# A change to a kernel

A Trainium2 kernel in Tile. Each change is traced through the code before it is run; then its result is given, and at the end why.

## The inputs

From the reference program:

~~~python
D_MODEL = 1024
BATCH = 1
SEQ = 1024
DEPTH = 1
EPS = 1e-6
A_WIDTH = 768
A_GROUPS = 4
A_GROUP_DIM = A_WIDTH // A_GROUPS
CHUNK = 128
B_PATTERNS = ((128, 1), (512, 4), (2048, 16))
B_GROUPS = len(B_PATTERNS)
B_HEADS_PER_GROUP = 4
B_HEADS = B_GROUPS * B_HEADS_PER_GROUP
B_HEAD_DIM = 64
B_QKV_WIDTH = B_HEADS * B_HEAD_DIM
B_OUT_WIDTH = B_HEADS_PER_GROUP * B_HEAD_DIM
BLOCK = 128
MEM_LEN = 256
M_HEADS = 4
M_HEAD_DIM = 128
M_WIDTH = M_HEADS * M_HEAD_DIM
N_BRANCHES = 3
REL_BUCKETS = 32
REL_MAX_DISTANCE = 2048
IN_SIZES = (A_WIDTH, A_WIDTH, A_WIDTH,
            B_QKV_WIDTH, B_QKV_WIDTH, B_QKV_WIDTH, B_OUT_WIDTH,
            M_WIDTH, M_WIDTH,
            N_BRANCHES * D_MODEL)
IN_TOTAL = sum(IN_SIZES)
_first_inputs = first_inputs
_narrow_inputs = first_inputs
SSM_GROUP = 16
SSM_GROUPS = D_MODEL // 64
SSM_WIDTH = SSM_GROUPS * SSM_GROUP
SSM_STATE = 64
DIFF_HEADS = D_MODEL // 256
DIFF_HEAD_DIM = 64
SWA_Q_HEADS = D_MODEL // 256
WINDOW = 128
def setup_inputs(seed=0):
    out = dict(first_inputs(seed))
    for name, value in second_inputs(seed + 1).items():
        if name != "x":
            out[name + "_2"] = value
    return out
def setup_inputs(seed=0):
    import zlib
    import numpy as np
    out = dict(_drawn_inputs(seed))
    spreads = {}
    factors = {'norm_gain_2': 4.228,
     'ssm_lam_re_2': 64.0,
     'ssm_lam_im_2': 13.908,
     'ssm_log_step_2': 4.008,
     'ssm_b_re_2': 3.707,
     'ssm_b_im_2': 34.595,
     'ssm_c_re_2': 3.7,
     'ssm_c_im_2': 30.508,
     'ssm_d_2': 3.159,
     'glu_w_2': 3.814,
     'glu_b_2': 8.0,
     'diff_subln_2': 8.0,
     'swa_sinks_2': 64.0}
    for name, (base, spread) in spreads.items():
        noise = np.random.default_rng([zlib.crc32(name.encode()), seed]).standard_normal(out[name].shape)
        drawn = base * np.exp(spread * noise) if base else spread * noise
        out[name] = __import__('jax').numpy.asarray(drawn.astype(out[name].dtype))
    for name, factor in factors.items():
        out[name] = (out[name] * factor).astype(out[name].dtype)
    return out
~~~

## The kernel

This version passes the check below. Parts that the changes do not touch are left out, as marked.

~~~python
import heapq
import math
from contextlib import ExitStack
import concourse.bass as bass
import concourse.tile as tile
from concourse import mybir
import concourse._compat as _compat
def _quiet(msg, *args, **kwargs):
    pass
_compat.warn_once_per_call_stack = _quiet
_compat.log.warn_once_per_call_stack = _quiet
F32 = mybir.dt.float32
F32R = mybir.dt.float32r
AF = mybir.ActivationFunctionType
OP = mybir.AluOpType
AX = mybir.AxisListType
PSUM = bass.MemoryType.PSUM
DRAM = bass.MemoryType.DRAM
P = 128
S = 1024
D = 1024
EPS = 1e-6
# ... lines 23 to 29 left out
class Ev:
    __slots__ = ("t",)
    def __init__(self, t=None):
        self.t = t
class Res:
# ... lines 35 to 38 left out
    def take(self, n):
# ... lines 40 to 46 stand in the diff
        out.append(f"{gen.gi_code.co_name}:{gen.gi_frame.f_lineno}")
        if gen.gi_code.co_name == "acq":
            out.append(gen.gi_frame.f_locals["res"])
        gen = gen.gi_yieldfrom
    return "/".join(out)
class Sched:
    def __init__(self):
        self.clk = {"PE": 0.0, "ACT": 0.0, "DVE": 0.0, "POOL": 0.0, "DMA": 0.0, "HW": 0.0}
# ... lines 55 to 57 left out
        self.cur = None
    def spawn(self, gen, prio, name=""):
        t = Task()
        t.gen, t.prio, t.seq, t.wait, t.name = gen, prio, self.n, None, name
        t.t = self.cur.t if self.cur is not None else 0.0
        t.te, t.eng = t.t, None
        t.done = Ev()
        self.n += 1
        self.tasks.append(t)
        return t.done
    def op(self, eng, cost):
        c = self.cur
        start = max(self.clk[eng], (c.te if eng == "PE" else c.te + 0.06) if c.eng == eng else c.t)
        self.clk[eng] = c.te = start + cost
        c.t = c.te + LAT[eng]
        c.eng = eng
# ... lines 74 to 81 left out
    def run(self):
        while any(not t.name.startswith("w_") for t in self.tasks):
# ... lines 84 to 95 left out
            if isinstance(best.wait, Ev) and best.wait.t > best.t:
# ... lines 97 to 105 left out
TABLES = {AF.Exp: "e", AF.Tanh: "eg", AF.Gelu: "g", AF.Sin: "s"}
class Eng:
    def __init__(self, sched, name, eng):
        self.s, self.name, self.eng = sched, name, eng
    def __getattr__(self, fn):
        real = getattr(self.eng, fn)
# ... lines 112 to 139 stand in the diff
class Kern:
    def __init__(self, tc, I, out, dbg=None):
        self.tc, self.nc, self.I, self.out, self.dbg = tc, tc.nc, I, out, dbg
        s = self.s = Sched()
        nc = self.nc
        self.A = Eng(s, "ACT", nc.scalar)
        self.V = Eng(s, "DVE", nc.vector)
        self.G = Eng(s, "POOL", nc.gpsimd)
        self.R = {"t4": Res(20), "t2": Res(6), "t1": Res(4), "mm": Res(3), "x": Res(5),
                  "raw": Res(3), "whl": Res(4), "st": Res(4), "dp": Res(0), "wp": Res(0)}
        self.nm = 0
# ... lines 151 to 154 left out
    def acq(self, res, n=1):
        r = self.R[res]
        while len(r.free) < n:
            yield lambda: len(r.free) >= n
        t = r.take(n)
        c = self.s.cur
        if t > c.t:
            c.t = t
            c.eng = None
            yield
    def rel(self, res, n=1):
        t = self.s.cur.t
        for _ in range(n):
            heapq.heappush(self.R[res].free, t)
# ... lines 169 to 171 left out
    def t4(self, dt=F32, n="t4"):
        return self.t4p.tile([P, 1024], dt, name=self._name(n), tag="t4")
    def t2(self, dt=F32, n="t2", w=512):
        return self.t2p.tile([P, w], dt, name=self._name(n), tag="t2")
    def t1(self, dt=F32, n="t1"):
        return self.t1p.tile([P, 264], dt, name=self._name(n), tag="t1")
    def ps(self, tag):
        return self.psp[tag].tile([P, 512], F32, name=self._name("ps" + tag), tag=tag)
    def pso(self):
        return self.ps("x")[:, 0:256]
    def small(self, n, name):
        return self.smp.tile([P, n], F32, name=self._name(name), tag=f"sm{n}", bufs={16: 4, 20: 3}.get(n, 6))
    def mm(self, out, lhsT, rhs, start, stop):
# ... lines 185 to 198 stand in the diff
        clk = self.s.clk
        if c.eng != "DMA":
            c.te = c.t
        clk["HW"] = max(clk["HW"], c.te) + 0.47
        clk["DMA"] = max(clk["DMA"], clk["HW"] + 0.7) + kb / 352.0
        c.t = max(c.t, clk["DMA"] + 0.95)
        c.eng = "DMA"
    def hilo(self, hi, lo, src):
# ... lines 207 to 213 left out
        self.dma(dst, bass.AP(tensor=src_ap.tensor, offset=src_ap.offset + off, ap=[[0, P], [1, n]]), 64)
# ... lines 215 to 237 left out
    def w_conv(self):
        for w in self.wq:
            for g in w.grans:
# ... lines 241 to 243 left out
                hi = self.wp.tile([P, 1024], F32R, name=self._name("whi"), tag="whi")
                lo = self.wp.tile([P, 1024], F32R, name=self._name("wlo"), tag="wlo")
# ... lines 246 to 253 left out
    def unitA(self, w, xh, xl, tsl, deps, cont, prio, kdeps=None):
# ... lines 255 to 257 left out
        ps = self.ps("mm")[:, :256]
# ... lines 259 to 278 left out
                    pss.append(self.ps("mm")[:, :256])
# ... lines 280 to 297 left out
        ps = self.ps("mm")
# ... lines 299 to 315 left out
    def norm_rows(self, src, h, wrow, brow=None):
        ss = self.small(4, "nss")
        self.A.activation(h, src, AF.Square, accum_out=ss[:, 0:1])
# ... lines 319 to 326 left out
    def transpose_hilo(self, h, dst):
        for half in range(2):
            yield from self.acq("x")
            ps = self.ps("x")
            for j in range(4):
                k = half * 4 + j
# ... lines 333 to 335 left out
            oh, ol = dst(half)
            yield from self.hilo(oh, ol, psv)
            self.rel("x")
# ... lines 339 to 346 stand in the diff
        yield
        self.V.tensor_reduce(st[:, 0:nh], v, axis=AX.X, op=OP.add)
        if mul is None:
# ... lines 350 to 352 left out
        self.rstd_pow(st[:, 8:8 + nh], st[:, 4:4 + nh])
# ... lines 354 to 359 stand in the diff
        qn = yield from self.headnorm(ps, nh, hd, eps_add, mul)
        yield from self.acq("x")
        pst = self.ps("x")
        for j in range(2):
            self.tr(pst[:, j * P:(j + 1) * P], qn[:, j * P:(j + 1) * P])
        pv = pst[:, 0:256].rearrange("p (h t) -> p h t", h=2)
# ... lines 366 to 372 stand in the diff
        tc, nc, I = self.tc, self.nc, self.I
        with ExitStack() as ctx:
# ... lines 375 to 378 left out
            self.wp = ctx.enter_context(tc.tile_pool(name="w", bufs=4))
            self.t4p = ctx.enter_context(tc.tile_pool(name="t4", bufs=20))
            self.t2p = ctx.enter_context(tc.tile_pool(name="t2", bufs=6))
            self.t1p = ctx.enter_context(tc.tile_pool(name="t1", bufs=4))
            self.psp = {}
            for tag, n in (("mm", 3), ("x", 5)):
                self.psp[tag] = ctx.enter_context(tc.tile_pool(name="ps" + tag, bufs=n, space=PSUM))
            self.dp = ctx.enter_context(tc.tile_pool(name="dram", bufs=1, space=DRAM))
# ... lines 387 to 392 left out
    def plan(self):
        I = self.I
# ... lines 395 to 420 left out
        for th in range(2):
# ... lines 422 to 448 left out
    def main(self, upto):
        tc, nc, I, s = self.tc, self.nc, self.I, self.s
# ... lines 451 to 453 left out
        self.G.affine_select(self.ident, self.ident, pattern=[[1, P]], base=0, channel_multiplier=-1,
                             compare_op=OP.not_equal, fill=1.0)
# ... lines 456 to 469 left out
    def x_norm(self):
        I, s = self.I, self.s
# ... lines 472 to 474 left out
        evs = []
        def one(b):
# ... lines 477 to 534 left out
    def dense_b(self):
        I, s = self.I, self.s
        self.og_d = [self.dp.tile([S, 264], F32, name=f"og{g}_d") for g in range(3)]
        self.bias_ev = [Ev() for _ in range(3)]
# ... lines 539 to 544 stand in the diff
            grp.k_ev, grp.v_ev = [Ev() for _ in range(8)], [Ev() for _ in range(8)]
            grp.kalloc, grp.valloc, grp.balloc = [Ev(), Ev()], Ev(), Ev()
# ... lines 547 to 564 left out
    def bias_prep(self):
        yield self.x_started
        I = self.I
# ... lines 568 to 581 left out
        rel = oht[0:32, 400:412]
        self.dma(rel, I["rel_bias"], 2)
        yield
        row = self.t2()[0:4, 0:384]
        for g in range(3):
# ... lines 587 to 598 left out
            self.dma(rep_d[g], bass.AP(tensor=rb_d.tensor, offset=rb_d[g].offset, ap=[[384, 4], [0, P], [1, 384]]), 768)
# ... lines 600 to 602 left out
    def b_alloc(self, grp):
        g = grp.g
# ... lines 605 to 615 stand in the diff
        grp.bias = self.t4(F32, "bias").rearrange("p (h k) -> p h k", h=4)
        nk = 256 if g < 2 else P
        self.dma(grp.bias[:, :, :nk], bass.AP(tensor=self.rep_d.tensor, offset=self.rep_d[g].offset + 127,
                                              ap=[[383, P], [384 * P, 4], [1, nk]]))
        grp.balloc.t = self.s.cur.t
    def k_evac(self, grp, b, ps):
        half = b // 4
        yield grp.kalloc[half]
        pst, qn = yield from self.headnorm_T(ps, 4, 64, 0, 1.0 / 64, True)
        if b == 0:
            yield self.wqk_ev
        kT = qn[:, 0:256].rearrange("p (r t) -> p r t", r=2)
        self.A.activation(kT, pst, AF.Copy, scale=self.bwqk[:, 2:3])
# ... lines 629 to 645 stand in the diff
        self.A.activation(grp.V[b // 4][:, b % 4, :], ps, AF.Copy)
        self.rel("mm")
        grp.v_ev[b].t = self.s.cur.t
# ... lines 649 to 661 stand in the diff
            c0, blks = ((b - 1) * P, [b - 1, b]) if b else (0, [0])
        elif g == 1:
            c0, blks = (b // 2) * 256, ([b - 1, b] if b % 2 else [b])
        else:
            c0, blks = (b // 2) * 256, [b]
        yield grp.balloc
        yield from self.acq("t4", 2)
        sc = self.t4(F32, "sc").rearrange("p (h k) -> p h k", h=4)
        PT = self.t4(F32, "PT").rearrange("p (h k q) -> p h k q", h=4, k=2)
        yield from self.acq("t1")
        rows = self.t1(F32, "rows")
# ... lines 673 to 710 stand in the diff
            h = 2 * pr + s
            bt = grp.bias[:, h, 256 - n:256] if g < 2 else grp.bias[:, h, 0:P]
            self.V.tensor_tensor_reduce(out=sc[:, h, :n], in0=psS[:, s, u0:u0 + n], in1=bt, scale=1.0, scalar=LOW,
                                        op0=OP.add, op1=OP.max, accum_out=m[:, s:s + 1])
        self.rel("x")
        self.V.tensor_scalar(rows[:, 256 + 2 * pr:258 + 2 * pr], m, -1.0, None, op0=OP.mult)
        yield
        for s in range(2):
            h = 2 * pr + s
            self.A.activation(sc[:, h, :n], sc[:, h, :n], AF.Exp, bias=rows[:, 256 + h:257 + h],
                              accum_out=rows[:, 260 + h:261 + h])
# ... lines 722 to 758 left out
    def combine_all(self):
        evs = []
# ... lines 761 to 777 left out
    def combine_b(self, b, before):
        V, A = self.V, self.A
# ... lines 780 to 790 left out
        nm = c[:, 0:4]
# ... lines 792 to 804 left out
        V.tensor_scalar(den, den, 0.5, None, op0=OP.mult)
# ... lines 806 to 817 left out
        pst = self.ps("x")
# ... lines 819 to 827 left out
        I, V, A, cp = self.I, self.V, self.A, self.cp
# ... lines 829 to 835 left out
        self.G.affine_select(wsn, wsn, pattern=[[0, 4], [-1, P]], base=0, channel_multiplier=1, compare_op=OP.is_ge,
                             fill=0.0)
        yield
        yield from self.acq("x")
        ps = self.ps("x")
# ... lines 841 to 852 left out
        ps = self.ps("x")
# ... lines 854 to 866 left out
        ps = self.ps("x")
# ... lines 868 to 886 left out
        I, s = self.I, self.s
# ... lines 888 to 906 left out
        left = [24]
# ... lines 908 to 981 left out
        V = self.V
# ... lines 983 to 1000 left out
        ps = self.ps("x")
# ... lines 1002 to 1011 left out
        cp, I = self.cp, self.I
# ... lines 1013 to 1017 left out
        ps = self.ps("x")
# ... lines 1019 to 1026 left out
        yh, yl, done = [None] * n, [None] * n, [Ev() for _ in range(n)]
# ... lines 1028 to 1087 left out
        I, s = self.I, self.s
# ... lines 1089 to 1111 left out
        I, s = self.I, self.s
# ... lines 1113 to 1176 left out
        V, A, s = self.V, self.A, self.s
        pst = yield from self.headnorm_T(ps, 2, P, P * EPS, None)
# ... lines 1179 to 1188 left out
        psS = self.ps("x").rearrange("p (s k) -> p s k", s=2)
# ... lines 1190 to 1196 left out
        pr = self.t2(F32, "mpr").rearrange("p (s k) -> p s k", s=2)
# ... lines 1198 to 1251 left out
        I, V, A, cp = self.I, self.V, self.A, self.cp
# ... lines 1253 to 1258 left out
        rows = mt[0:40, 0:P]
# ... lines 1260 to 1264 left out
        ps = self.ps("x")
# ... lines 1266 to 1275 left out
        V.tensor_scalar(c, c, 0.5, None, op0=OP.mult)
# ... lines 1277 to 1324 left out
        V = self.V
# ... lines 1326 to 1334 left out
    def ssm_prep(self):
        I, V, A, G = self.I, self.V, self.A, self.G
        dp = self.dp
# ... lines 1338 to 1346 left out
        t2 = ta[:, 504:792].rearrange("p (c n) -> p c n", c=2)
# ... lines 1348 to 1369 left out
        mag, ang, kk, r, t0, t1 = new(), new(), new(), new(), new(), new()
# ... lines 1371 to 1377 left out
        V.tensor_scalar(kk, kk, MAGIC, None, op0=OP.add)
        V.tensor_scalar(kk, kk, MAGIC, None, op0=OP.subtract)
# ... lines 1380 to 1402 left out
        V.tensor_scalar(am1, abr, 1.0, None, op0=OP.subtract)
# ... lines 1404 to 1426 left out
        self.s.cur.t = t
# ... lines 1428 to 1449 left out
        for pr in range(8):
# ... lines 1451 to 1499 left out
        hi, lo, m_ev = {}, {}, [[Ev() for _ in range(8)] for _ in range(2)]
# ... lines 1501 to 1526 left out
    def out_proj_1(self):
        I, s, V, A = self.I, self.s, self.V, self.A
# ... lines 1529 to 1533 left out
        hi, lo, m_ev, xs, x_ev, xload = self.o1
        left = [4] * 8
        for th in range(2):
# ... lines 1537 to 1559 left out
    def finish_1(self, b, x2):
        A, V, s = self.A, self.V, self.s
# ... lines 1562 to 1564 left out
        s.cur.t = t
# ... lines 1566 to 1568 left out
        A.activation(junk, x2, AF.Square, accum_out=ss[:, 0:1])
# ... lines 1570 to 1574 left out
        evs = []
        def one(half):
# ... lines 1577 to 1585 left out
            for j in range(4):
                k = half * 4 + j
                A.activation(h[:, j * P:(j + 1) * P], ps[:, j * P:(j + 1) * P], AF.Identity,
                             scale=self.modc[:, 1, k:k + 1], bias=self.modc[:, 0, k:k + 1])
# ... lines 1590 to 1595 left out
        for half in range(2):
# ... lines 1597 to 1601 left out
    def block2(self, upto):
        I, s, V, A = self.I, self.s, self.V, self.A
        hh, hl = self.hk()
        self.y_d = [self.dp.tile([P, S], F32, name=f"y{k}_d") for k in range(6)]
        self.y_ev = [Ev() for _ in range(6)]
        if self.dbg is not None:
            for e in self.h_ev:
# ... lines 1609 to 1615 stand in the diff
            if h < 3:
# ... lines 1617 to 1620 left out
        if self.dbg is not None:
# ... lines 1622 to 1634 left out
        self.s.cur.t = t
        self.rel("t4")
    def dense_u(self):
# ... lines 1638 to 1640 left out
        U = [self.t4(F32, "U").rearrange("p (g k h) -> p g k h", g=8, k=8) for _ in range(2)]
        left = [8]
        done = Ev()
        w = self.w["u"]
        for j in range(8):
            def cont(ps, j=j):
                for i in range(2):
                    self.A.activation(U[i][:, :, 7 - j, :], ps[:, i * P:(i + 1) * P].rearrange("p (g h) -> p g h", g=8),
                                      AF.Copy)
                self.rel("mm")
                left[0] -= 1
                if left[0] == 0:
                    done.t = s.cur.t
                yield
            yield from self.unitA(w, hh, hl, slice(j, j + 8 * 127 + 1, 8), self.h_ev if j == 0 else [], cont, 20)
# ... lines 1656 to 1662 stand in the diff
        yield self.ssmp_ev
# ... lines 1664 to 1677 left out
        def win(pr):
            yield from self.acq("t1")
            wi = self.t1(F32, "wi")[:, 0:256].rearrange("p (c t) -> p c t", c=2)
            self.dma(wi, self.Win_d[:, pr], 128)
            yield
            yield from self.acq("x")
            ps = self.ps("x")[:, 0:256].rearrange("p (c t) -> p c t", c=2)
            for sx in range(2):
                for c in range(2):
                    self.mm(ps[sx * 64:(sx + 1) * 64, c, :], wi[:, c, sx * 64:(sx + 1) * 64],
                            UT[pr // 4][:, 2 * (pr % 4) + sx, :], True, True)
            self.rel("t1")
            yield
# ... lines 1691 to 1697 stand in the diff
        yield from self.acq("t2", 4)
        WoZ = []
        for i in range(2):
            z = self.t2(F32, "WoZ").rearrange("p (s c q) -> p s c q", s=2, c=2)
            G.memset(z, 0.0)
            WoZ.append(z)
        Yg = [self.t4(F32, "Yg").rearrange("p (g c) -> p g c", g=8) for _ in range(2)]
        for q in range(4):
# ... lines 1706 to 1716 left out
            for g4 in range(4):
                g = q * 4 + g4
                pr, sx = g // 2, g % 2
# ... lines 1720 to 1760 left out
        V.tensor_scalar(gb, gb, 0.5, None, op0=OP.mult)
# ... lines 1762 to 1764 left out
        V = self.V
# ... lines 1766 to 1797 left out
    def dense_glu(self):
        V, A, s = self.V, self.A, self.s
        yield self.glu_ev
        w = self.w["glu"]
        evs = []
        for e in range(2):
            left, left_ev = [2], [Ev()]
# ... lines 1805 to 1834 left out
    def diff_prep(self):
        I, V, A = self.I, self.V, self.A
# ... lines 1837 to 1857 left out
        self.lam_ev.t = self.s.cur.t
    def diff_alloc(self, H):
        h = H.h
        if h == 1:
            yield lambda: H.prev.left < 8
# ... lines 1863 to 1881 stand in the diff
        hh, hl = self.hk()
# ... lines 1883 to 1885 left out
        H = Grp()
# ... lines 1887 to 1893 stand in the diff
        s.spawn(self.diff_alloc(H), 25, "diff_alloc")
# ... lines 1895 to 1900 left out
        def units_k(th):
            tsl = slice(th * 512, (th + 1) * 512)
            def cont(ps):
# ... lines 1904 to 1913 stand in the diff
            for e in self.h_ev[4 * th:4 * th + 4]:
                yield e
            yield from self.unitB(wk, slice(0, P), hh, hl, tsl, [], cont, 20)
            if th:
                wk.done()
        def units_q(th):
# ... lines 1920 to 1934 stand in the diff
            yield from self.unitB(wq, slice(0, P), hh, hl, tsl, [], cont, 20)
            if th:
                wq.done()
        def units_v(bs):
            for b in bs:
                def cont(ps, b=b):
                    A.activation(H.V[b // 4][:, b % 4, :], ps, AF.Copy)
# ... lines 1942 to 1964 left out
        prev = []
        for i in range(8):
            prev.append(s.spawn(self.diff_block(H, i, prev[i - 2:i - 1] if i >= 2 else []), 22, "diff"))
    def diff_block(self, H, i, before):
        s, V, A = self.s, self.V, self.A
        h, n, th = H.h, (i + 1) * P, i // 4
# ... lines 1971 to 1973 left out
        yield H.k_ev[0]
# ... lines 1975 to 1983 stand in the diff
        def stream(sx):
            sc = pr[sx]
            for ch in range(nch):
                c0 = ch * 512
                wd = min(512, n - c0)
# ... lines 1989 to 2016 stand in the diff
        V.tensor_scalar(cf, st[:, 6:7], r[:, 1:2], self.lam[:, 3:4], op0=OP.mult, op1=OP.mult)
# ... lines 2018 to 2021 left out
        def trs(k0, nk):
# ... lines 2023 to 2028 left out
            PT = self.t2(F32, "dPT")
            A.activation(PT[:, :nk * P], pt[:, :nk * P], AF.Copy)
            self.rel("x")
            return PT
        parts = []
        for k0 in range(0, i + 1, 4):
# ... lines 2035 to 2041 stand in the diff
        yield from self.acq("x")
        psO = self.ps("x")[:, 0:P]
        for k0, nk, PT in parts:
            for k in range(nk):
                b = k0 + k
                self.mm(psO, PT[:, k * P:(k + 1) * P], H.V[b // 4][:, b % 4, (h % 2) * P:(h % 2 + 1) * P], b == 0, b == i)
# ... lines 2048 to 2055 left out
        A.activation(junk, o, AF.Square, accum_out=st[:, 11:12])
# ... lines 2057 to 2072 left out
        H.left -= 1
# ... lines 2074 to 2084 stand in the diff
        yield from self.acq("t4")
        H.z = self.t4(F32, "zd")
        w = self.w[("zd", H.h)]
        for th in range(2):
            tsl = slice(th * 512, (th + 1) * 512)
            yield from self.unitB(w, slice(0, P), hh, hl, tsl, [], self.z_evac(H.z[:, tsl], H.z_ev[th]), 20)
# ... lines 2091 to 2098 stand in the diff
        W_.valloc.t = self.s.cur.t
        yield from self.acq("t4", 1)
        W_.bias = self.t4(F32, "wbias").rearrange("p (h k) -> p h k", h=4)
        W_.sink = self.cp.tile([P, 4], F32, name="sink")
        self.bcast_row(W_.sink, I["swa_sinks_2"], 4)
        d = W_.bias[:, 3]
        G.iota(d, pattern=[[-1, 256]], base=P, channel_multiplier=1, allow_small_or_imprecise_dtypes=True)
        G.affine_select(d, d, pattern=[[-1, 256]], base=P, channel_multiplier=1, compare_op=OP.is_ge, fill=1e32)
        G.affine_select(d, d, pattern=[[1, 256]], base=-1, channel_multiplier=-1, compare_op=OP.is_ge, fill=1e32)
# ... lines 2108 to 2110 left out
        W_.balloc.t = self.s.cur.t
        for th in range(2):
# ... lines 2113 to 2115 left out
    def dense_swa(self, H3):
        s, V, A = self.s, self.V, self.A
        hh, hl = self.hk()
        W_ = Grp()
        W_.kalloc, W_.valloc, W_.balloc, W_.qalloc, W_.Q = Ev(), Ev(), Ev(), [Ev(), Ev()], {}
        W_.k_ev, W_.v_ev, W_.q_ev = [Ev(), Ev()], [Ev(), Ev()], [[Ev(), Ev()], [Ev(), Ev()]]
        W_.left = [4, 4]
        s.spawn(self.swa_alloc(W_), 25, "swa_alloc")
        w = self.w["wk"]
        for th in range(2):
            tsl = slice(th * 512, (th + 1) * 512)
            def cont(ps, th=th, tsl=tsl):
# ... lines 2128 to 2140 stand in the diff
            yield from self.unitB(w, slice(0, P), hh, hl, tsl, [], cont, 20)
        w.done()
        w = self.w["wv"]
        for th in range(2):
# ... lines 2145 to 2167 left out
        for th in range(2):
            tsl = slice(th * 512, (th + 1) * 512)
            for j in range(2):
                def cont(ps, th=th, j=j):
                    yield W_.qalloc[th]
# ... lines 2173 to 2181 stand in the diff
                    W_.q_ev[th][j].t = s.cur.t
                yield from self.unitB(wq[j], slice(0, P), hh, hl, tsl, [], cont, 20)
                if th:
                    wq[j].done()
        prev = []
        for b in range(8):
            prev.append(s.spawn(self.swa_block(W_, b, prev[b - 2:b - 1] if b >= 2 else []), 22, "swa"))
        wz = [self.w[("zw", j)] for j in range(2)]
        for th in range(2):
# ... lines 2191 to 2205 left out
    def swa_block(self, W_, b, before):
        s, V, A = self.s, self.V, self.A
        th = b // 4
        for e in before:
            yield e
        blks = [b - 1, b] if b else [0]
        nb = len(blks)
        c0, n = blks[0] * P, nb * P
# ... lines 2214 to 2223 left out
        sc = self.t4(F32, "wsc").rearrange("p (h k) -> p h k", h=4)
        PT = [self.t2(F32, "wPT").rearrange("p (h k q) -> p h k q", h=2, k=2) for _ in range(2)]
        st = self.small(20, "wst")
        def pair(kv):
# ... lines 2228 to 2236 stand in the diff
                V.tensor_tensor_reduce(out=sc[:, h, :n], in0=psS[:, sx, :n], in1=W_.bias[:, h, 256 - n:256], scale=1.0,
                                       scalar=W_.sink[:, h:h + 1], op0=OP.add, op1=OP.max, accum_out=st[:, h:h + 1])
            self.rel("x")
            V.tensor_scalar(st[:, 4 + 2 * kv:6 + 2 * kv], st[:, 2 * kv:2 * kv + 2], -1.0, None, op0=OP.mult)
            yield
            for sx in range(2):
                h = 2 * kv + sx
# ... lines 2244 to 2253 left out
        evs = [s.spawn(pair(kv), 22, "swa_pair") for kv in range(2)]
# ... lines 2255 to 2273 left out
        W_.left[th] -= 1
# ... lines 2275 to 2281 stand in the diff
        yield self.wz_ev[th, 0]
# ... lines 2283 to 2294 left out
        while th not in self.wyh:
# ... lines 2296 to 2301 left out
    def out_proj_2(self):
        I, s, V, A = self.I, self.s, self.V, self.A
# ... lines 2304 to 2308 left out
        def ysplit(kp, th):
# ... lines 2310 to 2317 left out
            if th == 0:
                hi, lo = [self.t4(F32R, "yh").rearrange("p (k t) -> p k t", k=2) for _ in range(2)]
            else:
                hi, lo = Y1[:, 0, 2 * kp:2 * kp + 2], Y1[:, 1, 2 * kp:2 * kp + 2]
# ... lines 2322 to 2339 left out
        def rows():
# ... lines 2341 to 2356 left out
        for th in range(2):
# ... lines 2358 to 2380 left out
        A, V = self.A, self.V
# ... lines 2382 to 2384 left out
        A.activation(junk, x3, AF.Square, accum_out=ss[:, 0:1])
# ... lines 2386 to 2398 left out
        self.kern, self.src, self.nk, self.ncols = kern, src, nk, ncols
        per = 1024 // ncols
        self.per = per
# ... lines 2402 to 2455 left out
~~~

## The check

Each version is built for the chip and then run in the instruction-level simulator with its race detector on. The run must end, and the outputs must be finite and agree with the reference within bounds. A version can fail by a data race, a semaphore race, a deadlock, NaN or inf, wrong values, a read of memory that it has not written, or a refusal by the build. The simulator fills memory that was never written with NaN and refuses most reads of bytes that still belong to an earlier tile. Tile gives a tile its slot at its first write; tiles of one tag take their slots in the order in which the code first writes them, while other ready work may be reordered; a deadlock over slots is found when the kernel is built.

## Change 1, to the kernel above

~~~diff
--- before.py
+++ after.py
@@ -40,7 +40,7 @@
         return max(heapq.heappop(self.free) for _ in range(n))
 class Task:
     __slots__ = ("gen", "prio", "seq", "t", "te", "eng", "wait", "done", "name")
-LAT = {"PE": 0.2, "ACT": 0.17, "DVE": 0.17, "POOL": 0.2, "DMA": 0.0}
+LAT = {"PE": 0.2, "ACT": 0.15, "DVE": 0.135, "POOL": 0.07, "DMA": 0.0}
 def _where(name, gen):
     out = [name]
     while gen is not None and gen.gi_frame is not None:
@@ -112,28 +112,24 @@
         name, s = self.name, self.s
         def call(*a, **k):
             r = real(*a, **k)
-            out = k["out"] if "out" in k else a[0]
-            n = out.free_size()
+            aps = [x for x in list(a) + list(k.values()) if isinstance(x, bass.AP)]
+            n = max(x.free_size() for x in aps)
+            psum = any(bass.MemoryType.PSUM in str(x.space) for x in aps)
             if name == "DVE":
-                ins = [x for x in list(a[1:]) + list(k.values()) if isinstance(x, bass.AP)]
-                n = max([n] + [x.free_size() for x in ins])
-                sb = all(x.space == out.space for x in ins) and bass.MemoryType.PSUM not in str(out.space)
+                rows = sum(x.free_size() == 1 for x in aps) if n > 1 else len(aps) - 2
+                one = fn in ("tensor_copy", "tensor_scalar", "memset") and not psum
+                rows -= fn == "tensor_tensor_reduce"
+                c = 0.068 + (0.52e-3 if one else 1.043e-3) * n + 0.061 * max(rows, 0)
                 if fn == "reciprocal":
                     c = 0.06 + 8.3e-3 * n
-                elif fn in ("tensor_copy", "tensor_scalar", "memset") and sb:
-                    c = 0.066 + 0.52e-3 * n
-                else:
-                    c = 0.066 + 1.04e-3 * n
-                if fn in ("scalar_tensor_tensor", "tensor_scalar"):
-                    c += 0.04
             elif name == "ACT":
-                c = 0.1 + 0.83e-3 * n + (0.19 if k.get("accum_out") is not None else 0.0)
+                c = (0.051 if psum else 0.0935) + 0.834e-3 * n + 0.0933 * (len(aps) - 2)
                 need = TABLES.get(a[2])
                 if need and s.table not in need:
                     s.table = need[0]
                     c += 1.28
             else:
-                c = 0.3 + 0.164 * n if k.get("op") == OP.pow else 0.1 + (0.7e-3 if fn == "memset" else 1.0e-3) * n
+                c = 0.3 + 0.164 * n if k.get("op") == OP.pow else 0.1 + (1.7e-3 if fn == "iota" else 1.0e-3) * n
             s.op(name, c)
             return r
         return call
@@ -185,14 +181,14 @@
         self.nc.tensor.matmul(out, lhsT, rhs, start=start, stop=stop)
         n = rhs.free_size()
         m = lhsT.free_size()
-        c = max(n, 64) / 2400.0 + 0.002
+        c = max(n, 64) / 2400.0 + 0.0005
         if lhsT.dtype != F32R:
-            c = max(4 * c, 0.16) if m > 64 else 2 * c
+            c = 2 * c if m == 64 else max(4 * c, 0.16)
         self.s.op("PE", c)
     def tr(self, out, in_):
         k = in_.shape[0]
         self.nc.tensor.transpose(out, in_, self.ident[:k, :k])
-        self.s.op("PE", 0.113)
+        self.s.op("PE", 0.108)
     def dma(self, out, in_, kb=512, eng=None):
         (eng or self.nc.sync).dma_start(out, in_)
         c = self.s.cur
@@ -339,8 +335,9 @@
         yield
     def headnorm(self, ps, nh, hd, eps_add, mul):
         n = nh * hd
-        yield from self.acq("t1")
-        qn = self.t1(F32, "qn")
+        prio, self.s.cur.prio = self.s.cur.prio, 10
+        yield from self.acq(self.hn)
+        qn = self.t2(F32, "qn") if self.hn == "t2" else self.t1(F32, "qn")
         st = self.small(12, "hst")
         v = qn[:, :n].rearrange("p (h d) -> p h d", h=nh)
         self.A.activation(qn[:, :n], ps, AF.Square)
@@ -354,6 +351,7 @@
         yield
         self.V.tensor_mul(v, ps.rearrange("p (h d) -> p h d", h=nh), st[:, 8:8 + nh, None].to_broadcast([P, nh, hd]))
         self.rel("mm")
+        self.s.cur.prio = prio
         yield
         return qn
     def headnorm_T(self, ps, nh, hd, eps_add, mul, keep=False):
@@ -366,7 +364,7 @@
         if keep:
             yield
             return pv, qn
-        self.rel("t1")
+        self.rel(self.hn)
         yield
         return pv
     def run(self, upto=99):
@@ -539,6 +537,7 @@
         s.spawn(self.bias_prep(), 30, "bias_prep")
         hh, hl = self.hk()
         self.b_done = []
+        self.hn = "t2"
         for g in range(3):
             grp = Grp()
             grp.g = g
@@ -605,11 +604,10 @@
         yield from self.acq("t4", 2)
         grp.V = [self.t4(F32, "bV").rearrange("p (b v) -> p b v", b=4) for _ in range(2)]
         grp.valloc.t = self.s.cur.t
-        grp.KA, grp.KB = [], []
+        grp.K = []
         for half in range(2):
-            yield from self.acq("t4", 4)
-            for K in (grp.KA, grp.KB):
-                K.append([self.t4(F32R, "K").rearrange("p (r t) -> p r t", r=2) for _ in range(2)])
+            yield from self.acq("t4", 2)
+            grp.K.append([self.t4(F32R, "K").rearrange("p (r t) -> p r t", r=2) for _ in range(2)])
             grp.kalloc[half].t = self.s.cur.t
         yield from self.acq("t4", 1)
         yield self.bias_ev[g]
@@ -629,17 +627,15 @@
         self.rel("x")
         yield
         c = slice(b % 4 * P, (b % 4 + 1) * P)
-        KA, KB = grp.KA[half], grp.KB[half]
         for s in range(2):
             src = kT[s * 64:(s + 1) * 64]
-            hi, lo = KA[s][0:64, :, c], KB[s][0:64, :, c]
+            K = grp.K[half][s]
+            hi, lo = K[s * 64:(s + 1) * 64, :, c], K[64 - s * 64:128 - s * 64, :, c]
             self.A.activation(hi, src, AF.Copy)
             yield
             self.V.tensor_sub(lo, src, hi.bitcast(F32))
-            self.A.activation(KA[s][64:128, :, c], src, AF.Copy)
-            yield
-            self.V.tensor_copy(KB[s][64:128, :, c], lo.bitcast(F32))
-        self.rel("t1")
+            yield
+        self.rel(self.hn)
         grp.k_ev[b].t = self.s.cur.t
     def v_evac(self, grp, b, ps):
         yield grp.valloc
@@ -649,13 +645,16 @@
     def q_chain(self, grp, b, ps):
         g = grp.g
         pst = yield from self.headnorm_T(ps, 4, 64, 64 * EPS, None)
-        yield from self.acq("t2")
-        Q2 = self.t2(F32R, "Q2").rearrange("p (h t) -> p h t", h=4)
+        yield from self.acq("t4")
+        Qt = self.t4(F32R, "Q")
+        Qh, Ql = [Qt[:, i * 512:(i + 1) * 512].rearrange("p (h t) -> p h t", h=4) for i in range(2)]
         for s in range(2):
-            src = pst[s * 64:(s + 1) * 64]
-            hi = Q2[0:64, s::2, :]
-            self.A.activation(hi, src, AF.Copy)
-            self.V.tensor_sub(Q2[64:128, s::2, :], src, hi.bitcast(F32))
+            hs, os = slice(s * 64, (s + 1) * 64), slice(64 - s * 64, 128 - s * 64)
+            src, lo = pst[hs], Ql[hs, s::2, :]
+            self.A.activation(Qh[hs, s::2, :], src, AF.Copy)
+            self.V.tensor_sub(lo, src, Qh[hs, s::2, :].bitcast(F32))
+            self.A.activation(Qh[os, s::2, :], src, AF.Copy)
+            self.V.tensor_copy(Ql[os, s::2, :], lo.bitcast(F32))
         self.rel("x")
         yield
         if g == 0:
@@ -673,38 +672,36 @@
         for e in sorted(set([c0 // P, c0 // P + 1] + blks)):
             yield grp.k_ev[e]
             yield grp.v_ev[e]
-        evs = [self.s.spawn(self.q_pair(grp, b, pr, c0, blks, Q2, sc, PT, rows), 18, "q_pair") for pr in range(2)]
+        evs = [self.s.spawn(self.q_pair(grp, b, pr, c0, blks, Qh, Ql, sc, PT, rows), 18, "q_pair") for pr in range(2)]
         for e in evs:
             yield e
-        self.rel("t2")
         grp.o_left -= 1
         if grp.o_left == 0:
             self.rel("t4", 3)
-        self.rel("t4", 2)
+        self.rel("t4", 3)
         dd = self.og_d[g]
         t0, step = ((b * P, 1), (b // 2 + 512 * (b % 2), 4), (b, 8))[g]
         self.dma(bass.AP(tensor=dd.tensor, offset=dd.offset + t0 * 264, ap=[[264 * step, P], [1, 264]]), rows, 132)
         self.rel("t1")
         self.b_done.append(Ev(self.s.cur.t))
-    def q_pair(self, grp, b, pr, c0, blks, Q2, sc, PT, rows):
+    def q_pair(self, grp, b, pr, c0, blks, Qh, Ql, sc, PT, rows):
         g, nb = grp.g, len(blks)
         u0, n = blks[0] * P - c0, nb * P
         yield from self.acq("x")
         psS = self.ps("x").rearrange("p (s k) -> p s k", s=2)
         halves = sorted({c0 // 512, (c0 + 255) // 512})
         for s in range(2):
-            q = Q2[:, 2 * pr + s, :]
             for half in halves:
                 lo = max(c0, half * 512)
                 hi = min(c0 + 256, half * 512 + 512)
                 o = psS[:, s, lo - c0:hi - c0]
                 ks = slice(lo - half * 512, hi - half * 512)
-                self.mm(o, q, grp.KA[half][s][:, pr, ks], True, False)
-                self.mm(o, q, grp.KB[half][s][:, pr, ks], False, True)
+                self.mm(o, Qh[:, 2 * pr + s, :], grp.K[half][s][:, pr, ks], True, False)
+                self.mm(o, Ql[:, 2 * pr + s, :], grp.K[half][s][:, pr, ks], False, True)
         for half in halves:
             grp.s_left[half] -= 1
             if grp.s_left[half] == 0:
-                self.rel("t4", 4)
+                self.rel("t4", 2)
         yield
         m = self.small(2, "bm")
         for s in range(2):
@@ -1609,7 +1606,7 @@
                 yield e
             self.dump("h2T", (self.hTh, self.hTl))
         yield from self.acq("t4", 4)
-        self.rel("dp", 2)
+        self.rel("dp", 4)
         heads = []
         for h in range(4):
             yield from self.dense_diff(h, heads)
@@ -1656,7 +1653,7 @@
         w.done()
         self.glu_ev = Ev()
         self.zs, self.zs_ev = {}, {}
-        s.spawn(self.ssm(U, done), 26, "ssm")
+        s.spawn(self.ssm(U, done), 21, "ssm")
     def ssm(self, U, done):
         I, s, V, A, G = self.I, self.s, self.V, self.A, self.G
         yield done
@@ -1691,7 +1688,7 @@
             for c in range(2):
                 A.activation(St[c][:, pr, :], ps[:, c, :], AF.Copy)
             self.rel("x")
-        evs = [s.spawn(win(pr), 26, "win") for pr in range(8)]
+        evs = [s.spawn(win(pr), 21, "win") for pr in range(8)]
         for e in evs:
             yield e
         yield from self.scan(St, A8t)
@@ -1863,19 +1860,20 @@
         yield from self.acq("t4", 2)
         H.K = [self.t4(F32R, "dK") for _ in range(2)]
         H.kalloc.t = self.s.cur.t
-        yield from self.acq("t4", 1)
-        H.bias = self.t4(F32, "dbias")
-        self.G.iota(H.bias, pattern=[[-1, 1024]], base=896, channel_multiplier=1, allow_small_or_imprecise_dtypes=True)
-        self.G.affine_select(H.bias, H.bias, pattern=[[-1, 1024]], base=896, channel_multiplier=1,
-                             compare_op=OP.is_ge, fill=1e32)
-        yield
-        self.V.tensor_scalar(H.bias, H.bias, -(2.0 ** -(5 + h)), None, op0=OP.mult)
+        if h == 0:
+            yield from self.acq("t4", 4)
+            self.dbias = self.t4(F32, "dbias")
+            self.G.iota(self.dbias, pattern=[[1, 1024]], base=-896, channel_multiplier=-1,
+                        allow_small_or_imprecise_dtypes=True)
+            self.G.affine_select(self.dbias, self.dbias, pattern=[[-1, 1024]], base=896, channel_multiplier=1,
+                                 compare_op=OP.is_ge, fill=-1e32)
+            yield
+            self.dQh = [self.t4(F32R, "dQh").rearrange("p (s t) -> p s t", s=2) for _ in range(2)]
+            self.dQl = self.t4(F32R, "dQl").rearrange("p (h t) -> p h t", h=2)
         H.balloc.t = self.s.cur.t
         for th in range(2):
             if h:
                 yield lambda: H.prev.qleft[th] == 0
-            yield from self.acq("t4", 2)
-            H.Q[th] = [self.t4(F32R, "dQ").rearrange("p (a t) -> p a t", a=2) for _ in range(2)]
             H.qalloc[th].t = self.s.cur.t
     def dense_diff(self, h, heads):
         s, V, A = self.s, self.V, self.A
@@ -1887,7 +1885,7 @@
         H.prev = heads[-1] if heads else None
         heads.append(H)
         H.h = h
-        H.kalloc, H.balloc, H.qalloc, H.Q = Ev(), Ev(), [Ev(), Ev()], {}
+        H.kalloc, H.balloc, H.qalloc = Ev(), Ev(), [Ev(), Ev()]
         H.k_ev, H.q_ev = [Ev(), Ev()], [Ev(), Ev()]
         H.z_ev = [Ev(), Ev()]
         H.left, H.qleft = 8, [4, 4]
@@ -1904,10 +1902,10 @@
                 yield H.kalloc
                 for sx in range(2):
                     src = ps[sx * 64:(sx + 1) * 64]
-                    hi = H.K[sx][0:64, tsl]
+                    hi = H.K[sx][sx * 64:(sx + 1) * 64, tsl]
                     A.activation(hi, src, AF.Copy)
                     yield
-                    V.tensor_sub(H.K[sx][64:128, tsl], src, hi.bitcast(F32))
+                    V.tensor_sub(H.K[sx][64 - sx * 64:128 - sx * 64, tsl], src, hi.bitcast(F32))
                     yield
                 self.rel("mm")
                 H.k_ev[th].t = s.cur.t
@@ -1920,15 +1918,14 @@
             tsl = slice(th * 512, (th + 1) * 512)
             def cont(ps):
                 yield H.qalloc[th]
+                f = 2.0 ** (2 + h)
                 for sx in range(2):
-                    src = ps[sx * 64:(sx + 1) * 64]
-                    q = H.Q[th][sx]
-                    hi, lo = q[0:64, 0], q[0:64, 1]
-                    A.activation(hi, src, AF.Copy, scale=0.125)
-                    A.activation(q[64:128, 0], src, AF.Copy, scale=0.125)
+                    hs = slice(sx * 64, (sx + 1) * 64)
+                    src, q = ps[hs], self.dQh[th][:, sx]
+                    A.activation(q[hs], src, AF.Copy, scale=f)
                     yield
-                    V.scalar_tensor_tensor(lo, src, 0.125, hi.bitcast(F32), op0=OP.mult, op1=OP.subtract)
-                    V.tensor_copy(q[64:128, 1], lo.bitcast(F32))
+                    V.scalar_tensor_tensor(self.dQl[hs, th], src, f, q[hs].bitcast(F32), op0=OP.mult, op1=OP.subtract)
+                    A.activation(q[64 - sx * 64:128 - sx * 64], src, AF.Copy, scale=f)
                     yield
                 self.rel("mm")
                 H.q_ev[th].t = s.cur.t
@@ -1975,9 +1972,14 @@
         if i >= 3:
             yield H.k_ev[1]
         yield H.balloc
-        yield from self.acq("dp")
+        yield from self.acq("dp", 1 + th)
         yield from self.acq("st")
-        pr = [self.t4(F32, "dp") for _ in range(2)]
+        slope = 2.0 ** -(5 + h)
+        if th:
+            pr = [self.t4(F32, "dp") for _ in range(2)]
+        else:
+            pr = self.t4(F32, "dp")
+            pr = [pr[:, sx * 512:(sx + 1) * 512] for sx in range(2)]
         st = self.small(16, "dst")
         nch = (n + 511) // 512
         evs = []
@@ -1989,28 +1991,27 @@
                 wn = max(wd, 256)
                 yield from self.acq("x")
                 ps = self.ps("x")
-                for a in range(2):
-                    q = H.Q[th][sx][:, a, i % 4 * P:(i % 4 + 1) * P]
-                    self.mm(ps[:, :wn], q, H.K[sx][:, c0:c0 + wn], a == 0, a == 1)
+                qs, ks, hs = slice(i % 4 * P, (i % 4 + 1) * P), slice(c0, c0 + wn), slice(sx * 64, (sx + 1) * 64)
+                self.mm(ps[:, :wn], self.dQh[th][:, sx, qs], H.K[sx][:, ks], True, False)
+                self.mm(ps[:, :wn], self.dQl[hs, th, qs], H.K[sx][hs, ks], False, True)
                 yield
                 bo = 896 - i * P + c0
-                V.tensor_tensor_reduce(out=sc[:, c0:c0 + wd], in0=ps[:, :wd], in1=H.bias[:, bo:bo + wd], scale=1.0,
+                V.tensor_tensor_reduce(out=sc[:, c0:c0 + wd], in0=ps[:, :wd], in1=self.dbias[:, bo:bo + wd], scale=1.0,
                                        scalar=LOW, op0=OP.add, op1=OP.max, accum_out=st[:, 2 * sx + ch:2 * sx + ch + 1])
                 self.rel("x")
                 yield
             nm = st[:, 4 + sx:5 + sx]
             if nch == 2:
-                V.tensor_scalar(nm, st[:, 2 * sx:2 * sx + 1], st[:, 2 * sx + 1:2 * sx + 2], -1.0, op0=OP.max, op1=OP.mult)
+                V.tensor_scalar(nm, st[:, 2 * sx:2 * sx + 1], st[:, 2 * sx + 1:2 * sx + 2], -slope, op0=OP.max,
+                                op1=OP.mult)
             else:
-                V.tensor_scalar(nm, st[:, 2 * sx:2 * sx + 1], -1.0, None, op0=OP.mult)
-            yield
-            A.activation(sc[:, :n], sc[:, :n], AF.Exp, bias=nm, accum_out=st[:, 6 + sx:7 + sx])
+                V.tensor_scalar(nm, st[:, 2 * sx:2 * sx + 1], -slope, None, op0=OP.mult)
+            yield
+            A.activation(sc[:, :n], sc[:, :n], AF.Exp, scale=slope, bias=nm, accum_out=st[:, 6 + sx:7 + sx])
         evs = [s.spawn(stream(sx), 22, "stream") for sx in range(2)]
         for e in evs:
             yield e
         H.qleft[th] -= 1
-        if H.qleft[th] == 0:
-            self.rel("t4", 2)
         r, cf = st[:, 8:10], st[:, 10:11]
         V.reciprocal(r, st[:, 6:8])
         yield self.lam_ev
@@ -2035,7 +2036,7 @@
             nk = min(4, i + 1 - k0)
             PT = yield from trs(k0, nk)
             parts.append((k0, nk, PT))
-        self.rel("dp")
+        self.rel("dp", 1 + th)
         yield
         for b in range(i + 1):
             yield H.v_ev[b]
@@ -2074,11 +2075,9 @@
         if H.left == 0:
             yield
             self.spill_y(2 + h, H.z)
-            self.rel("t4", 3)
-            if h % 2:
-                self.rel("t4", 2)
+            self.rel("t4", 4 if h % 2 else 2)
             if h == 3:
-                self.rel("t4", 2)
+                self.rel("t4", 6)
                 self.rel("wp", 2)
     def dense_zd(self, H):
         hh, hl = self.hk()
@@ -2091,8 +2090,8 @@
         w.done()
     def swa_alloc(self, W_):
         I, V, G = self.I, self.V, self.G
-        yield from self.acq("t4", 4)
-        W_.K = [[self.t4(F32R, "wK") for _ in range(2)] for _ in range(2)]
+        yield from self.acq("t4", 3)
+        W_.K, W_.Kl = [self.t4(F32R, "wK") for _ in range(2)], self.t4(F32R, "wKl")
         W_.kalloc.t = self.s.cur.t
         yield from self.acq("t4", 1)
         W_.V = self.t4(F32, "wV").rearrange("p (b v) -> p b v", b=8)
@@ -2128,13 +2127,12 @@
                 yield W_.kalloc
                 for sx in range(2):
                     src = ps[sx * 64:(sx + 1) * 64]
-                    KA, KB = W_.K[sx]
-                    hi, lo = KA[0:64, tsl], KB[0:64, tsl]
+                    hs = slice(sx * 64, (sx + 1) * 64)
+                    hi = W_.K[sx][hs, tsl]
                     A.activation(hi, src, AF.Copy)
-                    A.activation(KA[64:128, tsl], src, AF.Copy)
                     yield
-                    V.tensor_sub(lo, src, hi.bitcast(F32))
-                    V.tensor_copy(KB[64:128, tsl], lo.bitcast(F32))
+                    V.tensor_sub(W_.Kl[hs, tsl], src, hi.bitcast(F32))
+                    A.activation(W_.K[sx][64 - sx * 64:128 - sx * 64, tsl], src, AF.Copy)
                     yield
                 self.rel("mm")
                 W_.k_ev[th].t = s.cur.t
@@ -2173,9 +2171,10 @@
                     for sx in range(2):
                         src = ps[sx * 64:(sx + 1) * 64]
                         q = W_.Q[th][j][:, sx]
-                        A.activation(q[0:64], src, AF.Copy, scale=0.125)
+                        hi = q[j * 64:(j + 1) * 64]
+                        A.activation(hi, src, AF.Copy, scale=0.125)
                         yield
-                        V.scalar_tensor_tensor(q[64:128], src, 0.125, q[0:64].bitcast(F32), op0=OP.mult,
+                        V.scalar_tensor_tensor(q[64 - j * 64:128 - j * 64], src, 0.125, hi.bitcast(F32), op0=OP.mult,
                                                op1=OP.subtract)
                         yield
                     self.rel("mm")
@@ -2228,9 +2227,9 @@
             yield from self.acq("x")
             psS = self.ps("x").rearrange("p (s k) -> p s k", s=2)
             for sx in range(2):
-                q = W_.Q[th][kv][:, sx, b % 4 * P:(b % 4 + 1) * P]
-                for a in range(2):
-                    self.mm(psS[:, sx, :], q, W_.K[kv][a][:, c0:c0 + 256], a == 0, a == 1)
+                q, hs = W_.Q[th][kv][:, sx, b % 4 * P:(b % 4 + 1) * P], slice(kv * 64, (kv + 1) * 64)
+                self.mm(psS[:, sx, :], q, W_.K[kv][:, c0:c0 + 256], True, False)
+                self.mm(psS[:, sx, :], q[hs], W_.Kl[hs, c0:c0 + 256], False, True)
             yield
             for sx in range(2):
                 h = 2 * kv + sx
@@ -2275,7 +2274,7 @@
         if W_.left[th] == 0:
             self.rel("t4", 2)
             if th:
-                self.rel("t4", 8)
+                self.rel("t4", 7)
         yield
         while (th, 1) not in self.wz_ev:
             yield lambda: (th, 1) in self.wz_ev
~~~

### Trace

1. The diff, in order.
- `LAT`, `Eng.call`, `mm`, `tr`: cost figures of the Python list scheduler; only emission order moves.
- `headnorm`/`headnorm_T`: scratch `qn` comes from pool `self.hn`; priority is 10 while it runs. `dense_b` sets `self.hn = "t2"`.
- `b_alloc`, `k_evac`, `q_chain`, `q_pair`: four K tiles per half become two; Q moves from a t2 tile to one t4 tile (`Qh`, `Ql`).
- `block2`, `ssm`, `win`: `rel("dp", 4)`; priority 26 becomes 21.
- `diff_alloc`, `dense_diff`, `diff_block`, tail: shared `dbias`, `dQh`, `dQl`; slope moved into Exp; score tiles packed for `th == 0`; release counts.
- `swa_alloc`, K and Q evacuation, `pair`: K tiles 4 to 3, a 64-row second matmul, `rel("t4", 7)`.

2. Cost model. Can `n = max(x.free_size() for x in aps)` see an empty list? It would for `iota(self.dbias, ...)` if a tile were not a `bass.AP`. The old code called `out.free_size()`, and used `.space` and `.rearrange` on such values, which is consistent with an AP but does not prove the class. The class of a tile is not printed; no failure is shown. For ACT, `len(aps) - 2` only prices. Semaphores come from Tile's dependency tracking, so new costs cannot drop a wait.

3. `self.hn`. Is it set before its first read? `dense_b` sets it before its loop over groups, so `k_evac` and `q_chain` find it. The other printed caller is `headnorm_T(ps, 2, P, P * EPS, None)`, defined much later; the order in which the dense parts run is left out. Nothing printed resets `hn`, so each acquire and its release name the same pool. Widths: `t2` is 512 and n is 256. `k_evac` keeps qn and ends with `self.rel(self.hn)`; the q path releases inside `headnorm_T`. Balanced.

4. Group-B K algebra. For s=0: `K[0:64]` holds hi and `K[64:128]` lo. For s=1: hi at 64..127, lo at 0..63. `Qh[hs, s::2]` and `Qh[os, s::2]` are both the rounded q; `Ql` holds the residual in both halves. For h = 2*pr+s the stride `s::2` selects exactly the heads of parity s, and `[:, pr, ks]` is the matching pair index. Sum: qh·(kh+kl) + ql·(kh+kl), all four products as before. Every one of the 128 partitions of each operand is written before `k_ev` or before the spawn of `q_pair`.

5. Legality there. `tensor_sub(lo, src, hi.bitcast(F32))` in `k_evac` reads two SBUF inputs, kT at s*64 and hi at s*64: the same quadrant. The Trainium skill's VectorE page names a hang only where two SBUF inputs start in different quadrants, so the new placement removes that case. In `q_chain` src is PSUM, so there is one SBUF input. The cross-half `tensor_copy` has one input.

6. Group-B t4 counts. Allocated: V 2, K 2+2, bias 1. Released: 2 per half at `s_left == 0`, 3 at `o_left == 0`. A chain takes Q 1 and sc/PT 2 and releases 3. Could chains holding Q starve? A chain now holds one t4 while asking for two more; two groups' 14 tiles leave 6, so five or six waiting Qs would stop everything. Whether that many gather depends on the scheduler's choice. Older chains finish by returning three tiles, groups now need 7 instead of 11, and headnorm precedes each Q. The choosing lines of `run` are left out; the possibility stays open as a D risk, without a shown cycle.

7. Diff K and Q. Two K tiles: `K[sx]` has hi on half sx and lo on the other. `dQh[th][:, sx]` is qh on both halves; `dQl[hs, th]` is the residual. First matmul: qh·kh + qh·kl. Second, over 64 rows with both operands starting at sx*64: ql·kh. The dropped ql·kl is a product of two rounding residuals, negligible. All names: `dbias`, `dQh`, `dQl` are made under `h == 0` before `H.balloc` and `qalloc`; head 1 waits `H.prev.left < 8`. Head 0's cont waits `H.qalloc[th]`.

8. Reuse of `dQh` by the next head: `yield lambda: H.prev.qleft[th] == 0` comes before its write, and `qleft` falls only after both streams were emitted. The reads thus precede the overwrite in program order and Tile adds the WAR wait. Closed.

9. Scale. f = 2^(2+h), slope = 2^-(5+h), product 2^-3 = 0.125. `iota` gives j-896-p, the negated distance; the select keeps 896-j+p >= 0 and fills -1e32. For h=0, 1e32/32 still drives Exp to 0. Bias nm = -slope·max, in both branches of `nch`. Head 3: f=32, slope 1/256; finite. Indices: i=0 has bo=896, wd=128, end 1024; i=5 with c0=512 has bo=768, wd=256; i=7 with c0=512 has bo=512, wd=512. All end at 1024.

10. Score tiles. For i=3, n=512 fits a half of one 1024-wide tile; i=4 takes two. `rel("dp", 4)` matches four acquired t4, in units of one. `acq("dp", 1 + th)` waits for all its units together, and the block returns `1 + th` after the transposes. Then `st` has four; a holder of it no longer needs dp.

11. Diff releases. Old: 3 (K 2, bias), 2 for V on odd heads, 2 extra at h=3. New: 2 or 4, and 6 at h=3, which is the old 2 plus dbias, two dQh and dQl. The per-`qleft` release is gone with its acquire. Balanced against the passing code's count.

12. Row tiles in one bank. The PSUM page says two TensorE writes from different row tiles of one tiling mode collide. Here the first matmul covers all 128 rows and the second 64 of those rows, so the two are not in one tiling mode. In `stream`, sx=0 and sx=1 own separate banks. In `pair`, both sx share a bank, but kv is fixed, so both half matmuls use the same 64 rows. MATMULs complete in program order per the TensorE page. `start=True` for sx=1 clears bits of sx=0's finished group only.

13. SWA. `K[kv]` has kh on both halves; `Q[th][kv]` has qh on half kv and ql on the other; the full matmul gives qh·kh + ql·kh. `q[hs]` with `Kl[hs]` adds qh·kl. `Kl` rows are written for sx=0 and 1 before `k_ev[th]`. Tiles 3, release 8 to 7: matched.

14. Weighing. Algebra, coverage, quadrant rules and slot counts close. The riskiest new access is the 64-row matmul accumulating into the bank of the full one; its tiling mode differs from the full one's and the order is program order. The remaining doubts are the hold-and-wait on t4 in `q_chain` and the hidden order that first reads `self.hn`. Forecast: the version passes.

Verdict before the run: it passes the check (chance of passing: 77 in 100).

### Result

The version passed the check.

## Why change 1 passed

A near version failed with a data race:

~~~text
PsumBankConflict: PSUM bank conflict (core 0): PE WRITE(psx_136_1022) and the earlier PE WRITE(psx_136_1022) both use PSUM bank 5, partitions 0-31, and nothing orders them: the earlier instruction is PE instruction #561 and engine PE is only synchronized with PE instructions through #529. PSUM collision: two Tensor Engine matmuls from different row tiles (stationary operands at SBUF partitions 0 and 64, tiling mode 64x128) write the same PSUM bank quadrant (partitions 0-127 and 0-127) without ordering. The PE array runs different row tiles of one tiling mode concurrently; on trn2 this is NRT error 1004 (PSUM_COLLISION) at 4 or more fp32 columns per matmul and silently wrong sums at 1-2 colum [cut]
~~~

From that version to this one (the hunks that bear on the fault; 10 others are left out):

~~~diff
--- before.py
+++ after.py
@@ -649,11 +648,12 @@
         yield from self.acq("t4")
         Qt = self.t4(F32R, "Q")
-        Qh, Ql = Qt[:, 0:512].rearrange("p (h t) -> p h t", h=4), Qt[:, 512:768].rearrange("p (r t) -> p r t", r=2)
+        Qh, Ql = [Qt[:, i * 512:(i + 1) * 512].rearrange("p (h t) -> p h t", h=4) for i in range(2)]
         for s in range(2):
-            hs = slice(s * 64, (s + 1) * 64)
-            src = pst[hs]
+            hs, os = slice(s * 64, (s + 1) * 64), slice(64 - s * 64, 128 - s * 64)
+            src, lo = pst[hs], Ql[hs, s::2, :]
             self.A.activation(Qh[hs, s::2, :], src, AF.Copy)
-            self.V.tensor_sub(Ql[hs], src, Qh[hs, s::2, :].bitcast(F32))
-            self.A.activation(Qh[64 - s * 64:128 - s * 64, s::2, :], src, AF.Copy)
+            self.V.tensor_sub(lo, src, Qh[hs, s::2, :].bitcast(F32))
+            self.A.activation(Qh[os, s::2, :], src, AF.Copy)
+            self.V.tensor_copy(Ql[os, s::2, :], lo.bitcast(F32))
         self.rel("x")
         yield
@@ -692,5 +692,4 @@
         halves = sorted({c0 // 512, (c0 + 255) // 512})
         for s in range(2):
-            hs = slice(s * 64, (s + 1) * 64)
             for half in halves:
                 lo = max(c0, half * 512)
@@ -699,5 +698,5 @@
                 ks = slice(lo - half * 512, hi - half * 512)
                 self.mm(o, Qh[:, 2 * pr + s, :], grp.K[half][s][:, pr, ks], True, False)
-                self.mm(o, Ql[hs, pr, :], grp.K[half][s][hs, pr, ks], False, True)
+                self.mm(o, Ql[:, 2 * pr + s, :], grp.K[half][s][:, pr, ks], False, True)
         for half in halves:
             grp.s_left[half] -= 1
~~~

The place that could most easily break is `q_pair`. One tile, `psS = self.ps("x").rearrange("p (s k) -> p s k", s=2)`, takes the scores of s=0 and s=1, so both share one PSUM bank. The passing line is `self.mm(o, Ql[:, 2 * pr + s, :], grp.K[half][s][:, pr, ks], False, True)`. Both of its operands span all 128 partitions, which `V.tensor_copy(Ql[os, s::2, :], lo.bitcast(F32))` makes possible by filling the other half of the residual.

The near version had `self.mm(o, Ql[hs, pr, :], grp.K[half][s][hs, pr, ks], False, True)`: stationary rows 0–63 for s=0 and 64–127 for s=1, in that same tile. Its message reports stationary operands at partitions 0 and 64, mode 64x128, both writing `psx_136_1022`. It names no source line; these two matmuls are the likely pair, since no other printed site there does this.

The rule stands in the message and in the PSUM page of the Trainium skill: different row tiles of one tiling mode must not write one bank × quadrant unordered, and queue order does not suffice. The kernel before the change was protected by `q = Q2[:, 2 * pr + s, :]`, also 128 rows. The other 64-row matmuls that the change adds avoid it: `stream` takes a bank per `sx`, and in `pair` `hs` depends on `kv` alone.

The trace in hindsight. The forecast was right. Step 12 decided it: it applied the row-tile rule, found separate banks for sx=0 and sx=1 in `stream`, and one row half per `kv` in `pair`. It left out `q_pair`, the site of the near fault; step 4 supplies that case, with all 128 partitions of each operand written. 

Step 2 rested on the unprinted class of a tile. Step 3 rested on the left-out order of the dense parts. Step 6 rested on the left-out choosing lines of `run`; its counts recompute (7 against 11 tiles, 14 for two groups, 6 left). The pass settles these for this build: no empty `aps`, no unset `hn`, no t4 deadlock. A run on a chip was not run.

To carry over. When a change cuts a matmul to half of the partitions, list every matmul that writes the same PSUM bank and check that no two unordered ones of one tiling mode start at different row halves. Program order on TensorE does not protect two different row tiles of one tiling mode that write one bank × quadrant.
